# A change to a kernel

A Trainium2 kernel in Tile. Each change is traced through the code before it is run; then its result is given, and at the end why.

## The inputs

From the reference program:

~~~python
D_MODEL = 2048
BATCH = 1
SEQ = 256
DEPTH = 1
D_FF = 5632
FFN_RES_SCALE = 0.5
FOURIER_WIDTH = D_MODEL // 2
FOURIER_GROUPS = 4
FOURIER_GROUP_DIM = FOURIER_WIDTH // FOURIER_GROUPS
LRU_WIDTH = D_MODEL // 2
LRU_HEADS = 8
LRU_HEAD_DIM = LRU_WIDTH // LRU_HEADS
LRU_C = 8.0
N_DIRECTIONS = 2
CONV_WIDTH = 4
CONV_PAD_LEFT = 2
CONV_PAD_RIGHT = CONV_WIDTH - 1 - CONV_PAD_LEFT
N_BRANCHES = 2
IN_WIDTH = FOURIER_WIDTH + 2 * LRU_WIDTH + N_BRANCHES * D_MODEL
RMS_EPS = 1e-6
kernel_name = 'hybrid_fnet_rglru_macaron_encoder'
_drawn_inputs = setup_inputs
def setup_inputs(seed: int = 0) -> dict:
    key = jax.random.key(seed)
    ks = jax.random.split(key, 24)
    L, D, F = DEPTH, D_MODEL, D_FF
    H, Hd = LRU_HEADS, LRU_HEAD_DIM
    def nrm(k, shape, fan_in):
        return jax.random.normal(k, shape, jnp.float32) * (fan_in ** -0.5)
    def gain(k, shape):
        return 1.0 + 0.01 * jax.random.normal(k, shape, jnp.float32)
    def bias(k, shape):
        return 0.01 * jax.random.normal(k, shape, jnp.float32)
    a_c = jax.random.uniform(ks[14], (L, N_DIRECTIONS, H, Hd), jnp.float32, 0.9, 0.999)
    s_lam = a_c ** (1.0 / LRU_C)
    lru_lambda = jnp.log(s_lam) - jnp.log1p(-s_lam)
    return {
        'x': jax.random.normal(ks[0], (BATCH, SEQ, D), jnp.float32),
        'ffn1_norm': gain(ks[1], (L, D)),
        'ffn1_w_gate': nrm(ks[2], (L, D, F), D),
        'ffn1_w_up': nrm(ks[3], (L, D, F), D),
        'ffn1_w_down': nrm(ks[4], (L, F, D), F),
        'mix_norm': gain(ks[5], (L, D)),
        'w_in': nrm(ks[6], (L, D, IN_WIDTH), D),
        'b_gates': bias(ks[7], (L, N_BRANCHES, D)),
        'conv_w': nrm(ks[8], (L, CONV_WIDTH, LRU_WIDTH), CONV_WIDTH),
        'conv_b': bias(ks[9], (L, LRU_WIDTH)),
        'lru_wa': nrm(ks[10], (L, N_DIRECTIONS, H, Hd, Hd), Hd),
        'lru_ba': bias(ks[11], (L, N_DIRECTIONS, H, Hd)),
        'lru_wx': nrm(ks[12], (L, N_DIRECTIONS, H, Hd, Hd), Hd),
        'lru_bx': bias(ks[13], (L, N_DIRECTIONS, H, Hd)),
        'lru_lambda': lru_lambda,
        'proj_a': nrm(ks[15], (L, FOURIER_WIDTH, D), FOURIER_WIDTH),
        'proj_b': nrm(ks[16], (L, LRU_WIDTH, D), LRU_WIDTH),
        'w_out': nrm(ks[17], (L, D, D), D),
        'ffn2_norm': gain(ks[18], (L, D)),
        'ffn2_w_gate': nrm(ks[19], (L, D, F), D),
        'ffn2_w_up': nrm(ks[20], (L, D, F), D),
        'ffn2_w_down': nrm(ks[21], (L, F, D), F),
        'final_norm': gain(ks[22], (D,)),
    }
def setup_inputs(seed=0):
    import zlib
    import numpy as np
    out = dict(_drawn_inputs(seed))
    spreads = {}
    factors = {'ffn1_norm': 8.0,
     'mix_norm': 23.437,
     'b_gates': 46.238,
     'lru_ba': 64.0,
     'lru_bx': 53.038,
     'ffn2_norm': 63.893,
     'final_norm': 32.016,
     'conv_b': 8.0}
    for name, (base, spread) in spreads.items():
        noise = np.random.default_rng([zlib.crc32(name.encode()), seed]).standard_normal(out[name].shape)
        drawn = base * np.exp(spread * noise) if base else spread * noise
        out[name] = __import__('jax').numpy.asarray(drawn.astype(out[name].dtype))
    for name, factor in factors.items():
        out[name] = (out[name] * factor).astype(out[name].dtype)
    return out
~~~

## The kernel

This version passes the check below.

~~~python
from contextlib import ExitStack
import concourse.bass as bass
import concourse.tile as tile
from concourse import mybir
from concourse._compat import with_exitstack
F32 = mybir.dt.float32
F32R = mybir.dt.float32r
AF = mybir.ActivationFunctionType
ALU = mybir.AluOpType
P = 128
T = 256
D = 2048
F = 5632
KD = D // P
KF = F // P
NH = 8
EPS = 1e-6
CH = 16
PC = 8
WARM = 10
X_AFTER = {1: 4, 2: 8, 4: 12}
HT = 130
NB = F // 512
SPLIT = [0] + [3, 4] * 5
GROUPS_DN = [(2, 4)] + [(1, KF)] * (KD // 2 - 2)
def pair_order(s):
    rest, seven = list(range(s, 8)), list(range(s))
    out = [rest.pop(0)]
    while rest or seven:
        if len(rest) > len(seven) + 1 or not seven:
            out.append(rest.pop(0))
        else:
            out.append(seven.pop(0))
            if rest:
                out.append(rest.pop(0))
    return out
C_G1, C_GM, C_G2, C_GF = 0, 16, 32, 48
C_BG = 64
C_CW = 96
C_CB = 128
C_BA = 136
C_BX = 152
C_LAM = 168
NPAR = 184
@with_exitstack
def encoder_kernel(ctx: ExitStack, tc, xT, par, tab, gu1, dn1, win, gates_w, proj, wout, gu2, dn2, eye, outT):
    nc = tc.nc
    ACT, DVE, PE, SP = nc.scalar, nc.vector, nc.tensor, nc.sync
    no_sync = mybir.DependencyInfo(mybir.DependencyClass.NoSync, mybir.DependencyReason.DATA)
    def traced():
        return nc.cur_bb.bb.instructions
    def keep_order(start):
        last = {}
        for i in traced()[start:]:
            if i.engine in last:
                tc.add_manual_dep(i, last[i.engine].name, no_sync, reason="the program's order")
            last[i.engine] = i
    const = ctx.enter_context(tc.tile_pool(name="const", bufs=1))
    wraw = ctx.enter_context(tc.tile_pool(name="wraw", bufs=3))
    unit = ctx.enter_context(tc.tile_pool(name="unit", bufs=35))
    wspl = ctx.enter_context(tc.tile_pool(name="wspl", bufs=8))
    work = ctx.enter_context(tc.tile_pool(name="work", bufs=2))
    psum = ctx.enter_context(tc.tile_pool(name="psum", bufs=4, space=bass.MemoryType.PSUM))
    dram = ctx.enter_context(tc.tile_pool(name="dram", bufs=1, space=bass.MemoryType.DRAM))
    pr = const.tile([P, NPAR], F32, name="pr")
    ones = const.tile([P, P], F32, name="ones")
    DVE.memset(ones, 1.0)
    sp8 = const.tile([P, 16], F32, name="sp8")
    nsp8 = const.tile([P, 16], F32, name="nsp8")
    ACT.copy(sp8, ones[:, 0:16])
    ident = const.tile([P, P], F32, name="ident")
    def unit_tile(dt, shape=(P, 2, 512), name="u"):
        return unit.tile(list(shape), dt, tag="u", name=name)
    class Residual:
        def __init__(self):
            self.new()
        def new(self):
            self.tiles = [unit_tile(F32, (P, 4, T), name="x") for _ in range(KD // 4)]
        def __getitem__(self, key):
            p, k, t = key
            if isinstance(k, int):
                return self.tiles[k // 4][p, k % 4, t]
            assert k.start // 4 == (k.stop - 1) // 4
            return self.tiles[k.start // 4][p, k.start % 4:k.start % 4 + k.stop - k.start, t]
        def put(self, to):
            for i, t in enumerate(self.tiles):
                SP.dma_start(to[:, 4 * i:4 * i + 4, :], t)
        def get(self, src):
            self.new()
            for i, t in enumerate(self.tiles):
                SP.dma_start(t, src[:, 4 * i:4 * i + 4, :])
    x = Residual()
    def new_ps():
        return psum.tile([P, 2, 512], F32, tag="ps", name="ps")
    def col(c):
        return pr[:, c:c + 1]
    warm = new_ps()
    for i in range(WARM):
        PE.matmul(warm[:, 0, 0:P], lhsT=ones, rhs=ones, start=True, stop=True)
    streams = [("gu1", gu1), ("dn1", dn1), ("win", win), ("gates", gates_w), ("proj", proj), ("wout", wout),
               ("gu2", gu2), ("dn2", dn2)]
    chunks, items, first_item = [], [], {}
    for nm, ap in streams:
        first_item[nm] = len(items)
        for c in range(ap.shape[0]):
            if nm in ("gu1", "gu2"):
                blk, n = divmod(c, 8)
                seven = pair_order(SPLIT[blk])[n] < SPLIT[blk]
                items.append((len(chunks), "seven" if seven else "eight" if SPLIT[blk] else "plain"))
            else:
                items += [(len(chunks), h) for h in range(CH // PC)]
            chunks.append(ap[c])
    raws, pieces = {}, {}
    st = {"load": 0, "prep": 0}
    def load_upto(c):
        while st["load"] <= min(c, len(chunks) - 1):
            r = wraw.tile([P, CH * P], F32, tag="raw", name="raw")
            if st["load"] == 0:
                SP.dma_start(pr[:, 0:C_BG], par[:, 0:C_BG])
                SP.dma_start(x[:, 0:2, :], xT[:, 0:2, :])
                SP.dma_start(r[:, 0:4 * P], chunks[0][:, 0:4 * P])
                SP.dma_start(x[:, 2:4, :], xT[:, 2:4, :])
                SP.dma_start(r[:, 4 * P:8 * P], chunks[0][:, 4 * P:8 * P])
                SP.dma_start(r[:, 8 * P:16 * P], chunks[0][:, 8 * P:16 * P])
            elif st["load"] <= 4:
                c = st["load"]
                half = CH * P // 2
                SP.dma_start(r[:, 0:half], chunks[c][:, 0:half])
                SP.dma_start(r[:, half:], chunks[c][:, half:])
                if c in X_AFTER:
                    k = X_AFTER[c]
                    SP.dma_start(x[:, k:k + 4, :], xT[:, k:k + 4, :])
                if c == 4:
                    SP.dma_start(pr[:, C_BG:], par[:, C_BG:])
            else:
                SP.dma_start(r, chunks[st["load"]])
            raws[st["load"]] = r
            st["load"] += 1
    def hi_lo(src, cuts=((0, 2),), pool=None):
        hi, lo = ((pool or wspl).tile([P, 2, 512], F32R, tag="u" if pool else "w", name=n) for n in ("whi", "wlo"))
        for a, b in cuts:
            ACT.copy(hi[:, a:b, :], src[:, a:b, :])
            DVE.tensor_tensor(lo[:, a:b, :], src[:, a:b, :], hi[:, a:b, :].bitcast(F32), ALU.subtract)
        return hi, lo
    def prep_eight(r, first, pool=None):
        out = {}
        for i, names in ((0, ("B12", "B11")), (2, ("B21", "B22"))):
            hi, lo = hi_lo(r[:, i:i + 2, :], ((0, 1), (1, 2)) if first and i == 0 else ((0, 2),), pool)
            for k, n in enumerate(names):
                out[n] = (hi[:, k, :], lo[:, k, :])
        return out
    def prep_seven(r, out):
        b13, b22, t24h, t13h = (unit_tile(F32R, name=n) for n in ("bh", "b22", "t24h", "t13h"))
        t13, t24 = unit_tile(F32, name="t13"), unit_tile(F32, name="t24")
        ACT.copy(b13, r[:, 1:3, :])
        ACT.copy(b22[:, 0, :], r[:, 3, :])
        DVE.tensor_tensor(t13, r[:, 0:4:3, :], r[:, 1::-1, :], ALU.subtract)
        DVE.tensor_tensor(t24[:, 0, :], r[:, 3, :], t13[:, 0, :], ALU.subtract)
        DVE.tensor_tensor(t24[:, 1, :], r[:, 2, :], t24[:, 0, :], ALU.subtract)
        out["B22"] = (b22[:, 0, :], b22[:, 1, :])
        def rest():
            ACT.copy(t24h, t24)
            ACT.copy(t13h, t13)
            DVE.tensor_tensor(b22[:, 1, :], r[:, 3, :], b22[:, 0, :].bitcast(F32), ALU.subtract)
            for names, src, hi in ((("B11", "B21"), r[:, 1:3, :], b13), (("T2", "T4"), t24, t24h), (("T1", "T3"), t13, t13h)):
                lo = unit_tile(F32R, name="lo")
                DVE.tensor_tensor(lo, src, hi.bitcast(F32), ALU.subtract)
                for k, n in enumerate(names):
                    out[n] = (hi[:, k, :], lo[:, k, :])
        return rest
    def prep_upto(q, between=None):
        while st["prep"] <= min(q, len(items) - 1):
            i = st["prep"]
            c, kind = items[i]
            load_upto(c + 2)
            r = raws[c].rearrange("p (s w) -> p s w", s=4)
            if kind == "seven":
                pieces[i] = {}
                rest = prep_seven(r, pieces[i])
                if between is not None:
                    between()
                rest()
            elif kind in ("eight", "plain"):
                pieces[i] = prep_eight(r, i == 0, unit if kind == "plain" and c % 2 else None)
            else:
                hi, lo = hi_lo(r[:, 2 * kind:2 * kind + 2, :])
                pieces[i] = tuple(z.rearrange("p a w -> p (a w)") for z in (hi, lo))
            st["prep"] += 1
            if st["prep"] == len(items) or items[st["prep"]][0] != c:
                del raws[c]
    LOOK = 2
    def run_stream(nm, ops, tile0=0, hooks={}):
        base = first_item[nm] + tile0 // PC
        for q0 in range(0, len(ops), PC):
            q = base + q0 // PC
            prep_upto(q + LOOK)
            hooks.get(q0 // PC, lambda: None)()
            hi, lo = pieces.pop(q)
            group = ops[q0:q0 + PC]
            for t, (o, mv, first, last, done, wide) in enumerate(group):
                w = hi[:, t * P:(t + 1) * P]
                if wide:
                    PE.matmul(o[:, 0:512], lhsT=w, rhs=mv(0, 512), start=first, stop=False)
                else:
                    PE.matmul(o[:, 0:256], lhsT=w, rhs=mv(0, 256), start=first, stop=False)
                    PE.matmul(o[:, 0:256], lhsT=w, rhs=mv(256, 512), start=False, stop=False)
            for t, (o, mv, first, last, done, wide) in enumerate(group):
                PE.matmul(o[:, 0:256], lhsT=lo[:, t * P:(t + 1) * P], rhs=mv(0, 256), start=False, stop=last)
            for op in group:
                if op[4] is not None:
                    op[4]()
    class Pair:
        def __init__(self):
            self.ps = None
        def side(self, i):
            def get():
                if self.ps is None:
                    self.ps = new_ps()
                return self.ps[:, i, :]
            return get
    class Lazy:
        def __init__(self, get):
            self.get, self.v = get, None
        def __getitem__(self, k):
            if self.v is None:
                self.v = self.get()
            return self.v[k]
    def pair_ops(jobs, cut=None, wide=True, each=False):
        n = len(jobs[0][0])
        cut = cut or n
        sides = []
        for m0, m1, done in jobs:
            pair = Pair()
            for i, movs in enumerate((m0, m1)):
                if each:
                    pair = Pair()
                    last = lambda done=done, pair=pair, i=i: done(pair.ps, i)
                else:
                    last = (lambda done=done, pair=pair: done(pair.ps)) if i else None
                sides.append((Lazy(pair.side(i)), movs, last))
        ops = []
        for k0 in range(0, n, cut):
            for o, movs, done in sides:
                for k in range(k0, k0 + cut):
                    ops.append((o, movs[k], k == 0, k == n - 1, done if k == n - 1 else None, wide))
        return ops
    def mov(tile_, i):
        return lambda a, b: tile_[:, i, a:b]
    def gather(ps, scale=None, name="t"):
        s = work.tile([P, 2, T], F32, tag="s", name="s")
        ACT.copy(s, ps[:, :, 256:512])
        t = work.tile([P, 2, T], F32, tag="t", name=name, bufs=3)
        DVE.tensor_tensor(t, ps[:, :, 0:256], s, ALU.add)
        return t
    def times_r(out, t, R):
        DVE.tensor_tensor(out, t, R.unsqueeze(1).to_broadcast([P, 2, T]), ALU.mult)
    def split_to(src, hi, lo):
        ACT.copy(hi, src)
        DVE.tensor_tensor(lo, src, hi.bitcast(F32), ALU.subtract)
    def gain_split(j, cg, mt):
        for i in range(2):
            k = 2 * j + i
            ACT.activation(mt[:, i, 0:256], x[:, k, :], AF.Copy, scale=col(cg + k))
            DVE.scalar_tensor_tensor(mt[:, i, 256:512], x[:, k, :], col(cg + k),
                                     mt[:, i, 0:256].bitcast(F32), ALU.mult, ALU.subtract)
    def sq_acc(j, acc):
        sq = acc if j == 0 else work.tile([P, 2, T], F32, tag="sq", name="sq")
        ACT.activation(sq, x[:, 2 * j:2 * j + 2, :], AF.Square)
        if j:
            DVE.tensor_tensor(acc, acc, sq, ALU.add)
    def rms_scale(acc):
        ps = new_ps()
        for i in range(2):
            PE.matmul(ps[:, 0, 0:256], lhsT=ones, rhs=acc[:, i, :], start=i == 0, stop=i == 1)
        ss = work.tile([P, 2, T], F32, tag="s", name="ss")
        ms, sd = ss[:, 0, :], ss[:, 1, :]
        DVE.tensor_scalar(ms, ps[:, 0, 0:256], 1.0 / D, EPS, ALU.mult, ALU.add)
        ACT.activation(sd, ms, AF.Sqrt)
        ye = work.tile([P, 2, T], F32, tag="t", name="ye", bufs=3)
        y, e = ye[:, 0, :], ye[:, 1, :]
        DVE.reciprocal(y, sd)
        DVE.tensor_tensor(e, ms, y, ALU.mult)
        DVE.tensor_tensor(e, e, y, ALU.mult)
        DVE.tensor_scalar(e, e, -0.5, 1.5, ALU.mult, ALU.add)
        R = work.tile([P, T], F32, tag="R", name="R")
        DVE.tensor_tensor(R, y, e, ALU.mult)
        return R
    def new_acc():
        return work.tile([P, 2, T], F32, tag="acc", name="acc")
    BANKS = ("P3", "P2", "P4", "X", "P1", "P6", "P5", "P7")
    EIGHT = [("P3", "A11", "B12"), ("P3", "A12", "B22"), ("P2", "A11", "B11"), ("P2", "A12", "B21"),
             ("P4", "A21", "B11"), ("P4", "A22", "B21"), ("X", "A21", "B12"), ("X", "A22", "B22")]
    SEVEN = [("P3", "S4", "B22"), ("P2", "A12", "B21"), ("P4", "A22", "T4"), ("P1", "A11", "B11"), ("P6", "S2", "T2"),
             ("P5", "S1", "T1"), ("P7", "S3", "T3")]
    def act_part(norm, p, name):
        i = int(name[1:])
        if name[0] == "S":
            t = norm.sm[p]
            return tuple(t[:, z, P * (i - 1):P * i] for z in range(2))
        row, k = i // 10 - 1, i % 10 - 1
        t = norm.m[p]
        return tuple(t[:, k, 256 * z + P * row:256 * z + P * (row + 1)] for z in range(2))
    def gate_up(nm, norm, hooks, gd, cols_at):
        base = first_item[nm]
        pb = [new_ps() for _ in range(4)]
        bank = {n: pb[i // 2][:, i % 2, :] for i, n in enumerate(BANKS)}
        late, ready, EARLY = [], [], 4
        def combine(b, n):
            g = late[0](n)
            if n == 4:
                late.pop(0)
                ready.append((b, g))
        def block(b):
            R = norm.cols
            a, d, g = (unit_tile(F32, name=n) for n in ("ga", "gd", "gb"))
            if SPLIT[b] == 0:
                def evict(n):
                    ACT.copy((a if n in ("P2", "P4") else d)[:, int(n in ("P4", "X")), :], bank[n])
                def rest(step):
                    if step < 2:
                        ACT.activation(a[:, step, :], a[:, step, :], AF.Silu, scale=norm.cols[:, step:step + 1])
                    if step > 2:
                        i = step - 3
                        DVE.scalar_tensor_tensor(g[:, i, :], d[:, i, :], norm.cols[:, i:i + 1], a[:, i, :], ALU.mult, ALU.mult)
                    return g
                return evict, rest
            c = unit_tile(F32, name="gc")
            xt = work.tile([P, 2 * T], F32, tag="s", name="xt")
            to = {"X": xt, "P3": d[:, 1, :], "P2": a[:, 0, :], "P1": g[:, 0, :], "P4": d[:, 0, :], "P6": a[:, 1, :],
                  "P5": c[:, 1, :], "P7": c[:, 0, :]}
            def evict(n):
                ACT.copy(to[n], bank[n])
            def add_to(o, t):
                nc.gpsimd.dma_start(o, t, accum_op=ALU.add)
            def both(t):
                return t.to_broadcast([P, 2, 512])
            def rest(step):
                if step == 0:
                    DVE.tensor_tensor(a, a, both(g[:, 0:1, :]), ALU.add)
                    DVE.tensor_tensor(xt, xt, c[:, 1, :], ALU.add)
                    DVE.tensor_tensor(c, c, both(a[:, 1:2, :]), ALU.add)
                elif step == 1:
                    add_to(d, c)
                    add_to(xt, c[:, 0, :])
                elif step == 2:
                    ACT.activation(a[:, 0, :], a[:, 0, :], AF.Silu, scale=R[:, 0:1])
                elif step == 3:
                    ACT.activation(d[:, 0, :], d[:, 0, :], AF.Silu, scale=R[:, 1:2])
                    DVE.scalar_tensor_tensor(g[:, 0, :], d[:, 1, :], R[:, 0:1], a[:, 0, :], ALU.mult, ALU.mult)
                else:
                    DVE.scalar_tensor_tensor(g[:, 1, :], xt, R[:, 1:2], d[:, 0, :], ALU.mult, ALU.mult)
                return g
            return evict, rest
        def turn(b, g):
            o = pb[3]
            for j in range(4):
                for h in range(2):
                    PE.transpose(o[:, j // 2, 256 * (j % 2) + P * h:256 * (j % 2) + P * (h + 1)],
                                        g[:, h, P * j:P * (j + 1)], ident)
            gt = unit_tile(F32, name="gt")
            ACT.copy(gt, o)
            ACT.dma_start(gd[b], gt)
        for b in range(NB):
            s = SPLIT[b]
            order = pair_order(s)
            todo = []
            for n, p in enumerate(order):
                prods = SEVEN if p < s else EIGHT
                if b == 0 and n == 0:
                    prods = sorted(prods, key=lambda z: z[1] in ("A12", "A22"))
                todo.append([(o, p, x, y) for o, x, y in prods])
            flat = [z[0] for w in todo for z in w]
            left = {o: flat.count(o) for o in set(flat)}
            begun, gone, out = set(), set(), []
            for n, w in enumerate(todo):
                q = base + 8 * b + n
                prep_upto(q + 1)
                hooks.get(8 * b + n, lambda: None)()
                if 8 * b + n == cols_at:
                    norm.columns(pb[2])
                parts = pieces.pop(q)
                for i, (o, p, x, y) in enumerate(w):
                    if b > 1 and n == 1 and i == 3:
                        turn(*ready.pop(0))
                    (xh, xl), (yh, yl) = act_part(norm, p, x), parts[y]
                    left[o] -= 1
                    for k, (lhs, rhs) in enumerate(((xh, yh), (xh, yl), (xl, yh))):
                        PE.matmul(bank[o], lhsT=lhs, rhs=rhs, start=o not in begun, stop=left[o] == 0 and k == 2)
                        begun.add(o)
                full = [o for i in range(0, 8, 2) for o in BANKS[i:i + 2] if o in left and left[o] == 0 and o not in gone
                        and all(left.get(z, 0) == 0 for z in BANKS[i:i + 2])]
                gone.update(full)
                if full and not out:
                    out.extend(block(b))
                    late.append(out[1])
                def empty(k):
                    for o in full[:k]:
                        out[0](o)
                    del full[:k]
                prep_upto(q + LOOK, lambda: empty(EARLY))
                empty(8)
                if b and n < 5:
                    combine(b - 1, n)
        return lambda n: combine(NB - 1, n), lambda: turn(*ready.pop(0))
    def ffn(gu_nm, dn_nm, norm, after, cols_at, hooks={}, last=None, dn_hooks={}):
        start = len(traced())
        gd = [dram.tile([P, 2, 512], F32, name=f"{dn_nm}_{b}") for b in range(NB)]
        G, raw_g = [], []
        def load_g(b):
            if b < NB:
                t = unit_tile(F32, name="gf")
                SP.dma_start(t, gd[b])
                raw_g.append(t)
        def split_g(b):
            if b < NB:
                for i in range(2):
                    G.append(unit_tile(F32R, name="G"))
                    split_to(raw_g[b][:, i, :].rearrange("p (a t) -> p a t", a=2), G[-1][:, :, 0:256], G[-1][:, :, 256:512])
        hooks = dict(hooks) | {8 * NB - 4: lambda: load_g(0), 8 * NB - 3: lambda: load_g(1), 8 * NB - 1: lambda: split_g(0)}
        combine, turn = gate_up(gu_nm, norm, hooks, gd, cols_at)
        def ahead(t):
            def run():
                if t < 5:
                    combine(t)
                if t in (1, 5):
                    turn()
                load_g(t + 2)
                split_g(t + 1)
            return run
        dn_hooks = dict(dn_hooks) | {2 * t: ahead(t) for t in range(NB)}
        movs = [(lambda a, b, k=k: G[k // 2][:, k % 2, a:b]) for k in range(KF)]
        jobs = []
        for j in range(KD // 2):
            def done(ps, j=j):
                residual(ps, j, 0.5)
                after(j)
            jobs.append((movs, movs, done))
        def last_done(ps, i):
            k = KD - 2 + i
            DVE.scalar_tensor_tensor(x[:, k, :], ps[:, i, 0:256], 0.5, x[:, k, :], ALU.mult, ALU.add)
            last(i)
        ops, j = [], 0
        for n, cut in GROUPS_DN:
            if last and j == KD // 2 - 1:
                ops += pair_ops([(movs, movs, last_done)], wide=False, each=True)
            else:
                ops += pair_ops(jobs[j:j + n], cut)
            j += n
        run_stream(dn_nm, ops, 0, dn_hooks)
        keep_order(start)
    def residual(ps, j, scale):
        xs = x[:, 2 * j:2 * j + 2, :]
        s = work.tile([P, 2, T], F32, tag="s", name="s")
        ACT.activation(s, ps[:, :, 256:512], AF.Copy, scale=scale)
        DVE.tensor_tensor(s, s, xs, ALU.add)
        DVE.scalar_tensor_tensor(xs, ps[:, :, 0:256], scale, s, ALU.mult, ALU.add)
    def root_columns(tot, y):
        ms, e = (work.tile([P, 2], F32, tag=n, name=n, bufs=1) for n in ("sm1", "sm3"))
        DVE.tensor_scalar(ms, tot[:, 0:2, 0], 1.0 / D, EPS, ALU.mult, ALU.add)
        ACT.activation(y, ms, AF.Sqrt)
        DVE.reciprocal(y, y)
        DVE.tensor_tensor(e, y, y, ALU.mult)
        DVE.scalar_tensor_tensor(e, e, -0.5, ms, ALU.mult, ALU.mult)
        DVE.scalar_tensor_tensor(y, e, 1.5, y, ALU.add, ALU.mult)
    class Norm:
        def __init__(self, cg):
            self.cg, self.m, self.R, self.acc, self.sm, self.cols = cg, [], None, None, {}, None
        def moving(self, j):
            mt = unit_tile(F32R, name="m")
            gain_split(j, self.cg, mt)
            self.m.append(mt)
        def square(self, j):
            if j == 0:
                self.acc = new_acc()
            sq_acc(j, self.acc)
        def sums(self, p):
            xg = work.tile([P, 2, T], F32, tag="t", name="xg", bufs=3)
            for i in range(2):
                ACT.activation(xg[:, i, :], x[:, 2 * p + i, :], AF.Copy, scale=col(self.cg + 2 * p + i))
            sf = work.tile([P, 4, P], F32, tag="s", name="sf")
            a11, a21, a12, a22 = (xg[:, k, P * h:P * (h + 1)] for k in range(2) for h in range(2))
            DVE.tensor_tensor(sf[:, 0, :], a21, a22, ALU.add)
            DVE.tensor_tensor(sf[:, 2, :], a11, a21, ALU.subtract)
            DVE.tensor_tensor(sf[:, 1, :], sf[:, 0, :], a11, ALU.subtract)
            DVE.tensor_tensor(sf[:, 3, :], a12, sf[:, 1, :], ALU.subtract)
            t = unit_tile(F32R, name="sm")
            split_to(sf.rearrange("p a t -> p (a t)"), t[:, 0, :], t[:, 1, :])
            self.sm[p] = t
        def columns(self, tot):
            for h in range(2):
                for i in range(2):
                    PE.matmul(tot[:, h, 0:1], lhsT=self.acc[:, i, h * P:(h + 1) * P], rhs=ones[:, 0:1],
                                     start=i == 0, stop=i == 1)
            self.cols = const.tile([P, 2], F32, name=f"cols{self.cg}")
            root_columns(tot, self.cols)
        def tile_ready(self, j):
            self.moving(j)
            self.square(j)
        def scale(self):
            if self.R is None:
                self.R = rms_scale(self.acc)
            return self.R
    def tables():
        tbc, tbt = unit_tile(F32, name="tbc"), unit_tile(F32, name="tbt")
        ACT.dma_start(tbc[:, :, 0:256], tab[:, :, 0:256])
        ACT.dma_start(tbt[:, :, 0:2 * HT], tab[:, :, 256:256 + 2 * HT])
        tch, tcos, tsin = (unit_tile(F32R, name=n) for n in ("tch", "tcos", "tsin"))
        split_to(tbc[:, :, 0:256], tch[:, :, 0:256], tch[:, :, 256:512])
        split_to(tbt[:, :, 0:HT], tcos[:, :, 0:HT], tcos[:, :, HT:2 * HT])
        split_to(tbt[:, :, HT:2 * HT], tsin[:, :, 0:HT], tsin[:, :, HT:2 * HT])
        return tch, tcos, tsin
    def decay():
        lam = pr[:, C_LAM:C_LAM + 16]
        ab = work.tile([P, 16], F32, tag="sm1", name="ab", bufs=1)
        ACT.activation(ab, lam, AF.Abs)
        ex = work.tile([P, 16], F32, tag="sm2", name="ex", bufs=1)
        ACT.activation(ex, ab, AF.Exp, scale=-1.0)
        dn = work.tile([P, 16], F32, tag="sm3", name="dn", bufs=1)
        DVE.tensor_scalar(dn, ex, 2.0, None, ALU.add)
        DVE.reciprocal(dn, dn)
        z = work.tile([P, 16], F32, tag="sm4", name="z", bufs=1)
        DVE.tensor_tensor(z, ex, dn, ALU.mult)
        z2 = work.tile([P, 16], F32, tag="sm5", name="z2", bufs=1)
        DVE.tensor_tensor(z2, z, z, ALU.mult)
        acc = work.tile([P, 16], F32, tag="sm6", name="pacc", bufs=1)
        DVE.memset(acc, 2.0 / 19)
        for n in range(17, 0, -2):
            DVE.tensor_tensor(acc, acc, z2, ALU.mult)
            DVE.tensor_scalar(acc, acc, 2.0 / n, None, ALU.add)
        DVE.tensor_tensor(acc, acc, z, ALU.mult)
        mx = work.tile([P, 16], F32, tag="sm7", name="mx", bufs=1)
        DVE.tensor_scalar(mx, lam, -1.0, 0.0, ALU.mult, ALU.max)
        DVE.tensor_tensor(mx, mx, acc, ALU.add)
        DVE.tensor_scalar(sp8, mx, 8.0, None, ALU.mult)
        DVE.tensor_scalar(nsp8, mx, -8.0, None, ALU.mult)
    def mix(nm, after):
        m, R_get = nm.m, nm.scale
        movs = [mov(m[k // 2], k % 2) for k in range(KD)]
        zhl, v, vhl, gl, gates, yhl = [], [], [], [], [], []
        def win_pairs(n, done):
            ops = []
            for j in range(n):
                ops += pair_ops([(movs, movs, lambda ps, j=j: done(j, ps))], KD // 2)
            return ops
        def rec_done(j, ps):
            R = R_get()
            t = gather(ps)
            zp = work.tile([P, 2, 260], F32, tag="zp", name="zp", bufs=1)
            DVE.memset(zp[:, :, 0:2], 0.0)
            DVE.memset(zp[:, :, 258:260], 0.0)
            times_r(zp[:, :, 2:258], t, R)
            if j % 2 == 0:
                v.append(unit_tile(F32, (P, 4, T), name="v"))
            vt = v[j // 2]
            vh = unit_tile(F32R, name="vh")
            for i in range(2):
                h = 2 * j + i
                o = vt[:, 2 * (j % 2) + i, :]
                w = [col(C_CW + 4 * h + k) for k in range(4)]
                ACT.activation(o, zp[:, i, 0:256], AF.Identity, scale=w[0], bias=col(C_CB + h))
                for k in range(1, 4):
                    DVE.scalar_tensor_tensor(o, zp[:, i, k:k + 256], w[k], o, ALU.mult, ALU.add)
            vs = vt[:, 2 * (j % 2):2 * (j % 2) + 2, :]
            split_to(vs, vh[:, :, 0:256], vh[:, :, 256:512])
            vhl.append(vh)
        def four_done(j, ps):
            t = gather(ps)
            times_r(t, t, R_get())
            zt = unit_tile(F32R, name="zt")
            split_to(t, zt[:, :, 0:256], zt[:, :, 256:512])
            zhl.append(zt)
        def gelu_done(j, ps):
            t = gather(ps)
            times_r(t, t, R_get())
            if j % 2 == 0:
                gl.append(unit_tile(F32, (P, 4, T), name="gl"))
            ACT.activation(gl[j // 2][:, 2 * (j % 2):2 * (j % 2) + 2, :], t, AF.Gelu_apprx_tanh)
        def gate_done(d, ps):
            t = gather(ps)
            times_r(t, t, R_get())
            if d % 2 == 0:
                gates.append(unit_tile(F32, (P, 4, T), name="gt"))
            for b in range(2):
                ACT.activation(gates[d // 2][:, 2 * (d % 2) + b, :], t[:, b, :], AF.Sigmoid, bias=col(C_BG + 16 * b + d))
        ahl = []
        def dft_channels(g):
            zt = zhl[g]
            ps = new_ps()
            for b in range(2):
                n = 0
                for k in range(2):
                    for z, t in ((0, 0), (0, 1), (1, 0)):
                        PE.matmul(ps[:, b, 0:256], lhsT=zt[:, k, 256 * z + b * P:256 * z + (b + 1) * P],
                                         rhs=tch[:, k, 256 * t:256 * (t + 1)], start=n == 0, stop=n == 5)
                        n += 1
            ab = unit_tile(F32R, name="ab")
            split_to(ps[:, :, 0:256], ab[:, :, 0:256], ab[:, :, 256:512])
            ahl.append((ab, ps))
        def dft_tokens(g):
            ab, ps = ahl[g]
            po = new_ps()
            for i, tabl in ((0, tcos), (1, tsin)):
                for k in range(2):
                    PE.matmul(po[:, i, 0:2 * HT], lhsT=ab[:, k, i * P:(i + 1) * P], rhs=tabl[:, k, 0:2 * HT],
                                     start=k == 0, stop=False)
                    PE.matmul(po[:, i, 0:HT], lhsT=ab[:, k, 256 + i * P:256 + (i + 1) * P], rhs=tabl[:, k, 0:HT],
                                     start=False, stop=k == 1)
            p128 = ps[0:1, 0, 256:256 + HT]
            n = 0
            for k in range(2):
                for z, t in ((0, 0), (0, 1), (1, 0)):
                    c0 = 256 * z + P
                    PE.matmul(p128, lhsT=ab[:, k, c0:c0 + 1], rhs=tcos[:, k, t * HT:(t + 1) * HT],
                                     start=n == 0, stop=n == 5)
                    n += 1
            s = work.tile([P, 2, T], F32, tag="s", name="s")
            pq = work.tile([P, 2, T], F32, tag="t", name="pq", bufs=3)
            y = work.tile([P, 2, T], F32, tag="t", name="y", bufs=3)
            ACT.copy(s[:, :, 0:HT], po[:, :, HT:2 * HT])
            DVE.tensor_tensor(pq[:, :, 0:HT], po[:, :, 0:HT], s[:, :, 0:HT], ALU.add)
            DVE.memset(pq[0:1, 1, 0:HT], 0.0)
            DVE.tensor_tensor(y[:, 0, 0:129], pq[:, 0, 0:129], pq[:, 1, 0:129], ALU.subtract)
            DVE.tensor_tensor(y[:, 1, 0:129], pq[:, 0, 0:129], pq[:, 1, 0:129], ALU.add)
            ACT.copy(y[0:1, 1, 0:129], p128[:, 0:129])
            ACT.copy(y[:, :, 129:256], y[:, ::-1, 127:0:-1])
            ACT.copy(y[0:1, :, 129:256], y[0:1, :, 127:0:-1])
            yt = unit_tile(F32R, name="ya")
            split_to(y, yt[:, :, 0:256], yt[:, :, 256:512])
            yhl.append(yt)
        def gelu_dft_done(j, ps):
            gelu_done(j, ps)
            if j < 3:
                dft_channels(j + 1)
            dft_tokens(j)
        ri, us, yb = {}, {}, []
        def lru_gate_done(h, which, ps):
            if (which, h // 2) not in ri:
                ri[which, h // 2] = unit_tile(F32, (P, 2, 2, T), name="ri")
            o = ri[which, h // 2]
            for d in range(2):
                ACT.activation(o[:, h % 2, d, :], ps[:, d, 0:256], AF.Sigmoid, bias=col((C_BA, C_BX)[which] + 2 * h + d))
        def lru_tanh(h):
            if h % 2 == 0:
                us[h // 2] = unit_tile(F32, (P, 2, 2, T), name="uu")
            for d in range(2):
                ACT.activation(us[h // 2][:, h % 2, d, :], ri[0, h // 2][:, h % 2, d, :], AF.Tanh,
                               scale=sp8[:, 2 * h + d:2 * h + d + 1])
        def lru_exp(h):
            for d in range(2):
                r = ri[0, h // 2][:, h % 2, d, :]
                ACT.activation(r, r, AF.Exp, scale=nsp8[:, 2 * h + d:2 * h + d + 1])
        def lru_root(p):
            a, u, ig = (z.rearrange("p a b t -> p (a b t)") for z in (ri[0, p], us[p], ri[1, p]))
            q = unit_tile(F32, (P, 4 * T), name="q")
            DVE.tensor_tensor(q, a, a, ALU.mult)
            DVE.scalar_tensor_tensor(u, q, 1.0, u, ALU.add, ALU.mult)
            ACT.activation(u, u, AF.Sqrt)
            DVE.tensor_tensor(u, u, ig, ALU.mult)
        def lru_scan(h):
            a, u = ri[0, h // 2][:, h % 2, :, :], us[h // 2][:, h % 2, :, :]
            vv = v[h // 4][:, h % 4, :]
            DVE.tensor_tensor(u, u, vv.unsqueeze(1).to_broadcast([P, 2, T]), ALU.mult)
            DVE.tensor_tensor_scan(u[:, 0, :], a[:, 0, :], u[:, 0, :], 0.0, ALU.mult, ALU.add)
            DVE.tensor_tensor_scan(u[:, 1, ::-1], a[:, 1, ::-1], u[:, 1, ::-1], 0.0, ALU.mult, ALU.add)
        def lru_out(p):
            u = us[p]
            y = work.tile([P, 2, T], F32, tag="t", name="yr", bufs=3)
            DVE.tensor_tensor(y, u[:, :, 0, :], u[:, :, 1, :], ALU.add)
            DVE.tensor_tensor(y, y, gl[p // 2][:, 2 * (p % 2):2 * (p % 2) + 2, :], ALU.mult)
            yt = unit_tile(F32R, name="yb")
            split_to(y, yt[:, :, 0:256], yt[:, :, 256:512])
            yb.append(yt)
        lru_hooks = {}
        for c in range(2):
            q = 144 * (c + 1) // PC + 1
            for n, f in enumerate([(lru_tanh, h) for h in range(4 * c, 4 * c + 4)] +
                                  [(lru_exp, h) for h in range(4 * c, 4 * c + 4)] +
                                  [(lru_root, p) for p in range(2 * c, 2 * c + 2)] +
                                  [(g, z) for p in range(2 * c, 2 * c + 2)
                                   for g, z in ((lru_scan, 2 * p), (lru_scan, 2 * p + 1), (lru_out, p))]):
                lru_hooks[q + n] = lambda f=f: f[0](f[1])
        run_stream("win", win_pairs(4, four_done), 0)
        tch, tcos, tsin = tables()
        run_stream("win", win_pairs(4, rec_done), 128)
        dft_channels(0)
        run_stream("win", win_pairs(4, gelu_dft_done), 256)
        ops = []
        for d in range(KD):
            ops += pair_ops([(movs, movs, lambda ps, d=d: gate_done(d, ps))], KD // 2)
            if d < NH:
                mv = [mov(vhl[d // 2], d % 2)]
                for which in range(2):
                    ops += pair_ops([(mv, mv, lambda ps, h=d, which=which: lru_gate_done(h, which, ps))], wide=False)
        run_stream("gates", ops, 0, lru_hooks)
        mg = []
        ops = []
        for d in range(KD):
            def done(ps, d=d):
                t = gather(ps)
                DVE.tensor_tensor(t, t, gates[d // 2][:, 2 * (d % 2):2 * (d % 2) + 2, :], ALU.mult)
                g = work.tile([P, T], F32, tag="g", name="mgd")
                DVE.tensor_tensor(g, t[:, 0, :], t[:, 1, :], ALU.add)
                if d % 2 == 0:
                    mg.append(unit_tile(F32R, name="mg"))
                split_to(g, mg[d // 2][:, d % 2, 0:256], mg[d // 2][:, d % 2, 256:512])
            ops += pair_ops([([mov(yhl[k // 2], k % 2) for k in range(8)], [mov(yb[k // 2], k % 2) for k in range(8)], done)])
        run_stream("proj", ops)
        ops = []
        for j in range(KD // 2):
            def done(ps, j=j):
                residual(ps, j, 1.0)
                after(j)
            mvs = [mov(mg[k // 2], k % 2) for k in range(KD)]
            ops += pair_ops([(mvs, mvs, done)], KD // 2)
        run_stream("wout", ops)
    n1 = Norm(C_G1)
    load_upto(2)
    for j in range(2):
        n1.moving(j)
        prep_upto(j)
    def each(f, js):
        return lambda: [f(j) for j in js]
    hooks = {0: each(n1.moving, [2, 3]), 1: each(n1.moving, [4, 5]), 2: each(n1.moving, [6]), 3: each(n1.moving, [7]),
             4: each(n1.square, range(3)), 5: each(n1.square, range(3, 6)), 6: each(n1.square, range(6, 8)),
             7: lambda: ACT.dma_start(ident, eye), 8: each(n1.sums, [3])}
    hooks |= {k: (lambda k=k, h=h: (h(), n1.sums(k - 3))) for k, h in list(hooks.items()) if 3 <= k <= 5}
    nm = Norm(C_GM)
    ffn("gu1", "dn1", n1, nm.tile_ready, 8, hooks, dn_hooks={14: lambda: x.get(xT), 30: decay})
    n2 = Norm(C_G2)
    mix(nm, n2.tile_ready)
    acc = new_acc()
    sums = []
    def gain(k):
        ACT.activation(x[:, k, :], x[:, k, :], AF.Copy, scale=col(C_GF + k))
    def final_pair(j):
        if j == KD // 2 - 1:
            return
        sq_acc(j, acc)
        if j == 0:
            ACT.activation(nsp8[:, 0:1], acc[:, 0, 0:1], AF.Sqrt)
        gain(2 * j)
        gain(2 * j + 1)
    def add_sums(t, start, stop):
        for h in range(2):
            PE.matmul(sums[0][:, h, 0:1], lhsT=t[:, h * P:(h + 1) * P], rhs=ones[:, 0:1], start=start, stop=stop)
    def final_last(i):
        k = KD - 2 + i
        sq = work.tile([P, 2, T], F32, tag="sq", name="sq")
        if i == 0:
            sums.append(new_ps())
            ACT.activation(sq[:, 0, :], x[:, k, :], AF.Square)
            DVE.tensor_tensor(acc[:, 0, :], acc[:, 0, :], sq[:, 0, :], ALU.add)
        else:
            DVE.tensor_tensor(sq[:, 0, :], x[:, k, :], x[:, k, :], ALU.mult)
            add_sums(sq[:, 0, :], False, True)
        gain(k)
    def sums_so_far():
        add_sums(acc[:, 0, :], True, False)
        add_sums(acc[:, 1, :], False, False)
    xd = dram.tile([P, KD, T], F32, name="xd")
    ffn("gu2", "dn2", n2, final_pair, 2, {2 + p: (lambda p=p: n2.sums(p)) for p in range(4)} | {6: lambda: x.put(xd)},
        last=final_last, dn_hooks={14: lambda: x.get(xd), 86: sums_so_far})
    tot = sums[0]
    y = work.tile([P, 2], F32, tag="sm2", name="sm2", bufs=1)
    root_columns(tot, y)
    Rp = new_ps()[:, 0, 0:256]
    dg = work.tile([P, T], F32, tag="R", name="dg")
    for h in range(2):
        DVE.tensor_scalar(dg[:, h * P:(h + 1) * P], ident, y[:, h:h + 1], None, ALU.mult)
        PE.matmul(Rp[:, h * P:(h + 1) * P], lhsT=ones, rhs=dg[:, h * P:(h + 1) * P], start=True, stop=True)
    for j in range(KD // 2):
        xs = x[:, 2 * j:2 * j + 2, :]
        DVE.tensor_tensor(xs, xs, Rp.unsqueeze(1).to_broadcast([P, 2, T]), ALU.mult)
        SP.dma_start(outT[:, 2 * j:2 * j + 2, :], xs)
def kernel(**inputs):
    import numpy as np
    import concourse.bacc as bacc
    from concourse.bass_utils import run_bass_kernel_spmd
    a = {k: np.asarray(v) for k, v in inputs.items()}
    def tiles(w):
        k, n = w.shape
        return w.reshape(k // P, P, n // P, P).transpose(2, 0, 1, 3)
    def chunked(t):
        t = t.reshape(-1, P, P)
        return np.ascontiguousarray(t.reshape(-1, CH, P, P).transpose(0, 2, 1, 3).reshape(-1, P, CH * P))
    def per_part(v):
        return v.reshape(-1, P).T
    def pairs(t):
        t = t.reshape(-1, 2, 2, KD // 2, P, P)
        return t.transpose(0, 2, 1, 3, 4, 5).reshape(-1, P, P)
    def gate_up(n):
        g, u = (a[f"{n}_w_{z}"][0].reshape(8, 2, P, NB, 512) for z in ("gate", "up"))
        out = np.empty((NB, 8, P, 4, 512), np.float32)
        for b in range(NB):
            for i, p in enumerate(pair_order(SPLIT[b])):
                for k, (z, h) in enumerate(((u, 0), (g, 0), (g, 1), (u, 1))):
                    out[b, i, :, k] = z[p, h, :, b]
        return out.reshape(NB * 8, P, CH * P)
    def down(n):
        t = tiles(a[f"{n}_w_down"][0])
        out, d = [], 0
        for c, cut in GROUPS_DN:
            g = t[2 * d:2 * (d + c)].reshape(2 * c, KF // cut, cut, P, P)
            out.append(g.transpose(1, 0, 2, 3, 4).reshape(-1, P, P))
            d += c
        return chunked(np.concatenate(out))
    w = a["w_in"][0]
    order = np.concatenate([256 * g + np.concatenate([np.arange(P + 1), np.arange(255, P, -1)]) for g in range(4)])
    four, rec, gelu, gts = (tiles(z) for z in (w[:, :1024][:, order], w[:, 1024:2048], w[:, 2048:3072], w[:, 3072:]))
    win = chunked(np.concatenate([pairs(four), pairs(rec), pairs(gelu)], axis=0))
    gts = pairs(np.stack([gts[:16], gts[16:]], axis=1)).reshape(16, 32, P, P)
    wa = a["lru_wa"][0].transpose(1, 0, 2, 3)
    wx = a["lru_wx"][0].transpose(1, 0, 2, 3)
    lru = np.concatenate([wa, wx], axis=1)
    gates = chunked(np.concatenate([np.concatenate([gts[:NH], lru], axis=1).reshape(-1, P, P),
                                    gts[NH:].reshape(-1, P, P)], axis=0))
    proj = chunked(np.stack([tiles(a["proj_a"][0][order]), tiles(a["proj_b"][0])], axis=1))
    cw = a["conv_w"][0].reshape(4, NH, P).transpose(2, 1, 0).reshape(P, 32)
    def heads(v):
        return v[0].reshape(2, NH, P).transpose(2, 1, 0).reshape(P, 16)
    par = np.concatenate([
        per_part(a["ffn1_norm"][0]), per_part(a["mix_norm"][0]), per_part(a["ffn2_norm"][0]), per_part(a["final_norm"]),
        per_part(a["b_gates"][0]), cw, per_part(a["conv_b"][0]),
        heads(a["lru_ba"]), heads(a["lru_bx"]), heads(a["lru_lambda"]),
    ], axis=1)
    cs = np.arange(256)
    kept = cs[:P + 1]
    rows = np.concatenate([cs[:P], cs[P:P + 1], cs[:P:-1]])
    def angle(i, j):
        return 2.0 * np.pi * ((i[:, None] * j[None, :]) % 256) / 256.0
    tab = np.concatenate([np.cos(angle(rows, kept)), np.sin(angle(rows, kept[1:P])),
                          np.cos(angle(cs, cs[:HT])), np.sin(angle(cs, cs[:HT]))], axis=1) / 16.0
    tab = tab.astype(np.float32).reshape(2, P, 256 + 2 * HT).transpose(1, 0, 2)
    xT = a["x"][0].T.reshape(KD, P, T).transpose(1, 0, 2)
    arrays = {
        "xT": xT, "par": par, "tab": tab,
        "gu1": gate_up("ffn1"), "dn1": down("ffn1"),
        "win": win, "gates_w": gates, "proj": proj, "wout": chunked(pairs(tiles(a["w_out"][0]))),
        "gu2": gate_up("ffn2"), "dn2": down("ffn2"),
    }
    arrays["eye"] = np.eye(P, dtype=np.float32)
    arrays = {k: np.ascontiguousarray(v) for k, v in arrays.items()}
    nc = bacc.Bacc("TRN2", target_bir_lowering=False, num_devices=1, dynamic_dma_scratch_size=1024)
    args = [nc.dram_tensor(k, v.shape, mybir.dt.from_np(v.dtype), kind="ExternalInput").ap() for k, v in arrays.items()]
    out = nc.dram_tensor("outT", (P, KD, T), F32, kind="ExternalOutput").ap()
    with tile.TileContext(nc) as tc:
        encoder_kernel(tc, *args, out)
    r = run_bass_kernel_spmd(nc, [arrays], core_ids=[0])
    got = r.results[0]["outT"]
    return np.ascontiguousarray(got.transpose(2, 1, 0).reshape(1, T, D))
~~~

## The check

Each version is built for the chip and then run in the instruction-level simulator with its race detector on. The run must end, and the outputs must be finite and agree with the reference within bounds. A version can fail by a data race, a semaphore race, a deadlock, NaN or inf, wrong values, a read of memory that it has not written, or a refusal by the build. The simulator fills memory that was never written with NaN and refuses most reads of bytes that still belong to an earlier tile. Tile gives a tile its slot at its first write; tiles of one tag take their slots in the order in which the code first writes them, while other ready work may be reordered; a deadlock over slots is found when the kernel is built.

## Change 1, to the kernel above

~~~diff
--- before.py
+++ after.py
@@ -21,8 +21,8 @@
 X_AFTER = {1: 4, 2: 8, 4: 12}
 HT = 130
 NB = F // 512
-SPLIT = [0] + [3, 4] * 5
-GROUPS_DN = [(2, 4)] + [(1, KF)] * (KD // 2 - 2)
+SPLIT = [0] + [4, 3, 4, 4, 3] * 2
+GROUPS_DN = [(3, 4)] + [(1, KF)] * (KD // 2 - 3)
 def pair_order(s):
     rest, seven = list(range(s, 8)), list(range(s))
     out = [rest.pop(0)]
@@ -189,11 +189,14 @@
             if st["prep"] == len(items) or items[st["prep"]][0] != c:
                 del raws[c]
     LOOK = 2
-    def run_stream(nm, ops, tile0=0, hooks={}):
+    def run_stream(nm, ops, tile0=0, hooks={}, later=False):
         base = first_item[nm] + tile0 // PC
+        waiting = []
         for q0 in range(0, len(ops), PC):
             q = base + q0 // PC
             prep_upto(q + LOOK)
+            if waiting and q0 // PC % 2:
+                waiting.pop(0)()
             hooks.get(q0 // PC, lambda: None)()
             hi, lo = pieces.pop(q)
             group = ops[q0:q0 + PC]
@@ -207,7 +210,9 @@
             for t, (o, mv, first, last, done, wide) in enumerate(group):
                 PE.matmul(o[:, 0:256], lhsT=lo[:, t * P:(t + 1) * P], rhs=mv(0, 256), start=False, stop=last)
             for op in group:
-                if op[4] is not None:
+                if op[4] is not None and later and q0 + PC < len(ops):
+                    waiting.append(op[4])
+                elif op[4] is not None:
                     op[4]()
     class Pair:
         def __init__(self):
@@ -402,8 +407,8 @@
                 if b and n < 5:
                     combine(b - 1, n)
         return lambda n: combine(NB - 1, n), lambda: turn(*ready.pop(0))
-    def ffn(gu_nm, dn_nm, norm, after, cols_at, hooks={}, last=None, dn_hooks={}):
-        start = len(traced())
+    def ffn(gu_nm, dn_nm, norm, after, cols_at, hooks={}, last=None, dn_hooks={}, start=None):
+        start = len(traced()) if start is None else start
         gd = [dram.tile([P, 2, 512], F32, name=f"{dn_nm}_{b}") for b in range(NB)]
         G, raw_g = [], []
         def load_g(b):
@@ -427,7 +432,7 @@
                 load_g(t + 2)
                 split_g(t + 1)
             return run
-        dn_hooks = dict(dn_hooks) | {2 * t: ahead(t) for t in range(NB)}
+        dn_hooks = dict(dn_hooks) | {3 * t: ahead(t) for t in range(NB)}
         movs = [(lambda a, b, k=k: G[k // 2][:, k % 2, a:b]) for k in range(KF)]
         jobs = []
         for j in range(KD // 2):
@@ -446,7 +451,7 @@
             else:
                 ops += pair_ops(jobs[j:j + n], cut)
             j += n
-        run_stream(dn_nm, ops, 0, dn_hooks)
+        run_stream(dn_nm, ops, 0, dn_hooks, True)
         keep_order(start)
     def residual(ps, j, scale):
         xs = x[:, 2 * j:2 * j + 2, :]
@@ -713,6 +718,7 @@
             mvs = [mov(mg[k // 2], k % 2) for k in range(KD)]
             ops += pair_ops([(mvs, mvs, done)], KD // 2)
         run_stream("wout", ops)
+    start = len(traced())
     n1 = Norm(C_G1)
     load_upto(2)
     for j in range(2):
@@ -725,7 +731,7 @@
              7: lambda: ACT.dma_start(ident, eye), 8: each(n1.sums, [3])}
     hooks |= {k: (lambda k=k, h=h: (h(), n1.sums(k - 3))) for k, h in list(hooks.items()) if 3 <= k <= 5}
     nm = Norm(C_GM)
-    ffn("gu1", "dn1", n1, nm.tile_ready, 8, hooks, dn_hooks={14: lambda: x.get(xT), 30: decay})
+    ffn("gu1", "dn1", n1, nm.tile_ready, 8, hooks, dn_hooks={14: lambda: x.get(xT), 30: decay}, start=start)
     n2 = Norm(C_G2)
     mix(nm, n2.tile_ready)
     acc = new_acc()
~~~

### Trace

1. Hunks in order.
 - `SPLIT` becomes 0,4,3,4,4,3,4,3,4,4,3. It touches host weight order, item kinds and unit/wspl slots.
 - `GROUPS_DN` becomes one group of 3 pairs (cut 4), then five single pairs. It touches PSUM tag "ps" and the dn weight order.
 - `run_stream` gains `later` and `waiting`: done callbacks are run at later odd groups, which moves PSUM reads and x updates.
 - `ffn` gains a `start` argument for `keep_order`.
 - The dn hooks move from `2 * t` to `3 * t`, changing dictionary keys.
 - dn streams run with `later=True`.
 - `start` is taken before `n1`, and passed to ffn1.

2. SPLIT. It has 1 + 5*2 = 11 entries, and NB = 5632/512 = 11. `pair_order(4)` gives 4,0,5,1,6,2,7,3; `pair_order(3)` gives 3,0,4,1,5,2,6,7. Host, `items` and `gate_up` all call the same function. Is `norm.sm[3]` ready in block 1, which now uses it? In ffn1 `8: each(n1.sums, [3])` runs at block 1, n = 0; p = 3 is used at n = 7. sums(0..2) come at hooks 3 to 5. In ffn2 sums come at hooks 2 to 5. A 4-to-4 boundary has items 7, 8, 7, the same run as the old 4-to-3 boundary, so the lookahead of two holds no more sevens at once. Closed.

3. GROUPS_DN. Pairs: 3 + 5 = 8 = KD/2. The first group has 6 sides of 4 tiles per cut, 24 tiles, so 3 run groups per cut and 11 cuts: groups 0 to 32. Each later pair has 88 tiles = 11 groups: 33 to 87. `down` reshapes 6 columns to (6, 11, 4) and transposes the cut first, matching `pair_ops`. The total of 704 tiles makes 44 chunks. Closed.

4. PSUM with three open pairs. Tag "ps" has 4 slots. At dn start pb[0..2] are evicted, while pb[3] is still needed by `turn` at t = 1 and t = 5, groups 3 and 15. Pairs 0, 1, 2 take three slots; the fourth is pb[3]. Pair 3 starts at group 33, after the turn at group 15. Does a delayed done starve pair 4 at group 44? Pair 0 ends at group 30 and is popped at 31; pair 1 ends at 31, popped at 33; pair 2 ends at 32, popped at 35. Three slots are free before 44. Closed.

5. `waiting` at the end of ffn2. Pair 6 ends at group 76, popped at 77. In pair 7 side 0 ends at tile 44, group 77 + 5 = 82; `last_done(ps, 0)` is popped at 83 and appends to `sums`. `86: sums_so_far` finds `sums[0]`. Group 87 has `q0 + PC == len(ops)`, so its done runs at once. Nothing stays in `waiting`. In ffn1 pair 7 is a normal pair and ends at 87 too. Closed.

6. Feeding of G at the new pace. `ahead(t)` at group 3t calls `split_g(t + 1)`; cut b of the movs reads G[2b] and G[2b+1] from group 3b. Block 0 is split at `8 * NB - 1`. Block 10 is split by `ahead(9)` at 27 and read at 30. `load_g(10)` comes in `ahead(8)`, after the turn in `ahead(5)` has stored it. Closed.

7. The merge `dict(dn_hooks) | {3 * t: ahead(t) for t in range(NB)}`: which keys collide? The right operand wins. Formerly the keys were 0,2,...,20. That covered 14 = 2*7, so the `x.get` entries did not run; the old x tiles simply stayed live and held the right values. Key 30 was free, so `decay` ran. Now the keys are 0,3,...,30. Key 14 is free, so `x.get` runs for the first time. Key 30 = 3*10 is taken by `ahead(10)`, and `30: decay` is lost.

8. Effect of `x.get` now running. `self.new()` makes 4 unit tiles, written by DMA at group 14. The first x update is `residual` at group 31 or later. In ffn1 the source `xT` equals the x not yet updated; in ffn2 `x.put(xd)` at gate-up hook 6 stored x first, and Tile orders the DRAM tile's write and read. Slots: at group 14 about 10 G tiles and a few gf tiles are live, m and sm being finished. At the end at most 22 G + 4 x + 8 m = 34 of 35, as when x stayed throughout. Closed.

9. Effect of the lost `decay`. What writes `sp8` and `nsp8` before the mixer? `ACT.copy(sp8, ones[:, 0:16])` writes sp8 with 1.0. For `nsp8` the writers are `DVE.tensor_scalar(nsp8, mx, -8.0, ...)` inside `decay`, and `ACT.activation(nsp8[:, 0:1], ...)` inside `final_pair`, which is traced in ffn2, after the mixer. `decay` has no other call: the only mention outside its definition is the overwritten dictionary entry.
 The reader is `lru_exp`: `ACT.activation(r, r, AF.Exp, scale=nsp8[:, 2 * h + d:2 * h + d + 1])`, scheduled by `lru_hooks` in the "gates" stream for every head. It is a real read: the Trainium skill's ScalarE page says a scale may be a per-partition pointer operand applied to every input element. So the first `lru_exp(0)` reads nsp8 columns 0 and 1, which nothing has written. `lru_tanh` meanwhile reads sp8 = 1.0, finite but wrong. The first fault is followed to failure.

10. `keep_order` from the earlier `start`. It adds only same-engine edges in traced order, so every edge runs forward. The newly covered span loads raws 0 to 2 into 3 slots; raw 3 is loaded in `prep_upto(1)`, after item 0's splits are traced. No slot waits for something traced later. Closed.

11. Weighing. No slot or PSUM deadlock and no race was found. The certain fault is the dropped `decay`: `nsp8` is read unwritten on every schedule, in the gates stream, before any output is made. The same bytes would show as NaN (E) if only a finiteness test caught them, and wrong decay values (F) lie behind that. The forecast is a read of never-written memory.

Verdict before the run: it reads memory that it has not written, or goes out of bounds (chance of passing: 3 in 100).

### Result

The version read memory that it had not written, or went out of bounds.

~~~text
RuntimeError: Attempt to read data for sbuf tensor nsp8_79 (id: 9) accessed memory that's uninitialized
~~~

## Trying a fix

Steps 7 and 9 found this fault: `nsp8_79` is the tile `nsp8`, left unwritten because `3 * t` with `t` = 10 takes key 30 from `decay`. The repair must give `decay` a free key between 0 and 87; 29 is no multiple of 3.

~~~diff
--- before.py
+++ after.py
@@ -732,5 +732,5 @@
     hooks |= {k: (lambda k=k, h=h: (h(), n1.sums(k - 3))) for k, h in list(hooks.items()) if 3 <= k <= 5}
     nm = Norm(C_GM)
-    ffn("gu1", "dn1", n1, nm.tile_ready, 8, hooks, dn_hooks={14: lambda: x.get(xT), 30: decay}, start=start)
+    ffn("gu1", "dn1", n1, nm.tile_ready, 8, hooks, dn_hooks={14: lambda: x.get(xT), 29: decay}, start=start)
     n2 = Norm(C_G2)
     mix(nm, n2.tile_ready)
~~~

At group 29 `decay` writes all 16 columns of `sp8` and `nsp8` before the mixer reads them. Its seven small work tiles have one slot each; `sm1` and `sm3` were last used by `root_columns` in gate-up. Keys 14 and 86 are no multiples of 3 and stay free. The remaining risk is the newly live `x.get`, or slots that the early failure hid; the counts, at most 34 of 35 unit slots, speak for a pass. Chance of passing: 88 in 100.

The patched version passed the check.

The pass shows that `nsp8` is written before it is read and that the values with the new `SPLIT` agree with the reference; the patched version was not run on a chip. The patch cures the fault and gives up no part of the change. It does not test the hunks singly. The printed hand-written keys no longer collide, but the union itself would still drop an entry silently if a key met one of the generated keys 0, 3, ..., 30. A new key for `decay` was not the only repair: `ahead(10)` combines, turns, loads and splits nothing, so generating the keys only up to `t` = 9 would also leave key 30 to `decay`. The read was refused in the run, after a build that had found no deadlock over slots, so the first failure hid no such deadlock; only the work tiles of `decay` were new to the second build.

## Why change 1 failed

The rule is one of the code's language: in `dict(dn_hooks) | {3 * t: ahead(t) for t in range(NB)}` the right operand replaces an entry of equal key. Before the change the generated keys ended at 20, which alone kept `decay` safe.

A chip would be harmed too (not run). The ScalarE page of the Trainium skill says the scale multiplies every input element, so leftover SBUF bytes would enter `Exp`, and `sp8` would stay 1.0.

The trace in hindsight. Steps 7 and 9 decided it.

Step 8 is false in a count: "At group 14 about 10 G tiles". `split_g(0)` ran in gate-up, and `ahead(0)` to `ahead(4)`, at groups 0 to 12, split blocks 1 to 5: six blocks of two, so 12. Of the `gf` tiles loaded by then only that of block 6 was still to be split, not a few. Its closing sum, 22 + 4 + 8 = 34 of 35, recounts correctly as an upper bound.

The second fault that step 9 named, `sp8` left at 1.0, is absent from the patched version, where `decay` overwrites it. That version keeps every other line of the change, so its pass supports steps 2 to 6, 8 in its conclusion, and 10, though it tests none of them alone.

To carry over. When a change alters the keys of dictionaries that are merged, list both key sets in full: see which entries are now overwritten or revived, and what each lost entry alone did.
